# A change to a kernel

A Trainium2 kernel in raw Bass. Each change is traced through the code before it is run; then its result is given, and at the end why.

## The inputs

From the reference program:

~~~python
D_MODEL = 1024
BATCH = 1
SEQ = 1024
DEPTH = 1
DEC_BATCH = 1
DEC_SEQ = 64
PAST_LEN = 1024
CHUNK = 64
Q_BLOCK = 128
H_A = 8
DH_A = 64
H_B = 4
DH_B = 64
DV_B = 2 * DH_B
W_A = H_A * DH_A
W_B = H_B * DV_B
D_FF = 2816
CONV_W = 3
EPS = 1e-6
LAYER_IDX = 1
LAMBDA_INIT = 0.8 - 0.6 * math.exp(-0.3 * (LAYER_IDX - 1))
ALIBI_SLOPES = np.array([2.0 ** (-8.0 * (i + 1) / H_B) for i in range(H_B)], dtype=np.float32)
SPLIT_POINTS = [W_A, 2 * W_A, 3 * W_A, 3 * W_A + H_A,
                3 * W_A + H_A + W_B, 3 * W_A + H_A + 2 * W_B, 3 * W_A + H_A + 3 * W_B,
                3 * W_A + H_A + 3 * W_B + D_MODEL]
N_IN = 3 * W_A + H_A + 3 * W_B + 2 * D_MODEL
kernel_name = 'hybrid_fox_diff_convffn_stream_step'
_drawn_inputs = setup_inputs
def setup_inputs(seed: int = 0) -> dict:
    key = jax.random.key(seed)
    keys = jax.random.split(key, 28)
    def n(i, shape, scale):
        return scale * jax.random.normal(keys[i], shape, jnp.float32)
    return {
        'x_prompt': n(0, (BATCH, SEQ, D_MODEL), 1.0),
        'x_sample': n(1, (DEC_BATCH, DEC_SEQ, D_MODEL), 1.0),
        'cache_a_k': n(2, (DEC_BATCH, PAST_LEN, H_A, DH_A), 1.0),
        'cache_a_v': n(3, (DEC_BATCH, PAST_LEN, H_A, DH_A), 1.0),
        'cache_a_logf': jax.nn.log_sigmoid(2.0 + n(4, (DEC_BATCH, PAST_LEN, H_A), 1.0)),
        'cache_b_k': n(5, (DEC_BATCH, PAST_LEN, H_B, 2, DH_B), 1.0),
        'cache_b_v': n(6, (DEC_BATCH, PAST_LEN, H_B, DV_B), 1.0),
        'state_ffn_conv': n(7, (DEC_BATCH, CONV_W - 1, 2 * D_FF), 1.0),
        'g_attn': 1.0 + n(8, (D_MODEL,), 0.1),
        'w_in': n(9, (D_MODEL, N_IN), D_MODEL ** -0.5),
        'b_f': 2.0 + n(10, (H_A,), 0.5),
        'qn_a': 1.0 + n(11, (DH_A,), 0.1),
        'kn_a': 1.0 + n(12, (DH_A,), 0.1),
        'qn_b': 1.0 + n(13, (DH_B,), 0.1),
        'kn_b': 1.0 + n(14, (DH_B,), 0.1),
        'lambda_q1': n(15, (DH_B,), 0.1),
        'lambda_k1': n(16, (DH_B,), 0.1),
        'lambda_q2': n(17, (DH_B,), 0.1),
        'lambda_k2': n(18, (DH_B,), 0.1),
        'subln_b': 1.0 + n(19, (DV_B,), 0.1),
        'w_oa': n(20, (W_A, D_MODEL), W_A ** -0.5),
        'w_ob': n(21, (W_B, D_MODEL), W_B ** -0.5),
        'w_out': n(22, (D_MODEL, D_MODEL), D_MODEL ** -0.5),
        'g_ffn': 1.0 + n(23, (D_MODEL,), 0.1),
        'w_up': n(24, (D_MODEL, 2 * D_FF), D_MODEL ** -0.5),
        'conv_w': n(25, (CONV_W, 2 * D_FF), CONV_W ** -0.5),
        'conv_b': n(26, (2 * D_FF,), 0.01),
        'w_down': n(27, (D_FF, D_MODEL), D_FF ** -0.5),
    }
def setup_inputs(seed=0):
    import zlib
    import numpy as np
    out = dict(_drawn_inputs(seed))
    spreads = {}
    factors = {'cache_a_logf': 4.407, 'qn_a': 3.28, 'lambda_k2': 4.028, 'conv_b': 8.0}
    for name, (base, spread) in spreads.items():
        noise = np.random.default_rng([zlib.crc32(name.encode()), seed]).standard_normal(out[name].shape)
        drawn = base * np.exp(spread * noise) if base else spread * noise
        out[name] = __import__('jax').numpy.asarray(drawn.astype(out[name].dtype))
    for name, factor in factors.items():
        out[name] = (out[name] * factor).astype(out[name].dtype)
    return out
~~~

## The kernel

This version passes the check below. Parts that the changes do not touch are left out, as marked.

~~~python
import math
from contextlib import ExitStack
import numpy as np
import concourse.bass as bass
from concourse import mybir
F32 = mybir.dt.float32
F32R = mybir.dt.float32r
I32 = mybir.dt.int32
ALU = mybir.AluOpType
ACT = mybir.ActivationFunctionType
AX = mybir.AxisListType.X
P = 128
D = 1024
T_P = 1024
T_S = 64
T = T_P + T_S
PAST = 1024
KB = D // P
DH = 64
H_A = 8
# ... lines 21 to 26 left out
BIG = 2.0 ** 100
# ... lines 28 to 30 left out
Z_QB = 3 * W_A + H_A
Z_KB, Z_VB = Z_QB + W_B, Z_QB + 2 * W_B
Z_G = Z_QB + 3 * W_B
UNITS = 8
TILES = [7, 8, 6, 5, 4, 3, 2, 1, 0]
# ... lines 36 to 58 stand in the diff
             **{a: [("L", b)] for a, b in WEIGHTS_AFTER[nxt].items()}}
    pending = []
    plan = [("GS",)]
    def jobs(names):
        for n in names:
            if n == "SPLIT":
                plan.append((n,))
            elif n[0] == "/":
                plan.append(("HALF", n[1:]))
            else:
                plan.append(("J", n))
                plan.extend(then.get(n, []))
                pending.extend(later.get(n, []))
    def flush():
        plan.extend(pending)
        pending.clear()
    plan.append(("S", 7, 0))
# ... lines 76 to 82 stand in the diff
    for n, i in enumerate(TILES):
        after = TILES[n + 1] if n + 1 < NT else None
        g = gaps[i]
        plan.append(("T", i, 0))
        if after is not None:
            plan.append(("S", after, 0))
# ... lines 89 to 94 stand in the diff
            plan.append(("S", after, 1))
        jobs(g[1])
        if kind == "A":
            plan.append(("AV", i, 1))
            flush()
        elif after is not None:
            plan.append(("C", after))
    plan.append(("OFIN",))
    flush()
    jobs(end)
    assert not pending
    return plan
WEIGHTS_AFTER = {True: {"Q0": "K", "K0": "V", "V2": "G0", "G00": "G1"}, False: {"G00": "G1"}}
BLOCKS = {True: ["Q", "K", "V", "G0", "G1"], False: ["G0", "G1"]}
SLOT = {"FIRST": 0, "Q": 0, "K": 1, "V": 0, "G0": 0, "G1": 1}
def plan_index(plan):
    job, s, grp = {}, {}, {}
# ... lines 112 to 121 left out
def build(nc, ins, outs):
# ... lines 123 to 126 left out
    (y_p, y_s, p_ak, p_av, p_alogf, p_bk, p_bv, p_conv, s_ak, s_av, s_alogf, s_bk, s_bv, s_conv) = outs
    w_in_v = w_in.rearrange("(k p) n -> p k n", p=P)
    col = lambda a, t: a.rearrange("o (t p) (u h) d -> u (o p) t (h d)", t=t, h=2)
    def heads(a, tiles):
        if len(a.shape) == 5:
            return a.rearrange("o (t p) u m d -> u (o p) t (m d)", t=tiles)
        if a.shape[3] == P:
            return a.rearrange("o (t p) u d -> u (o p) t d", t=tiles)
        return a.rearrange("o (t p) (u h) d -> u (o p) t (h d)", t=tiles, h=2)
# ... lines 136 to 138 left out
    c_scr = nc.dram_tensor("c_scr", (2, H_A, T), F32).ap()
# ... lines 140 to 143 left out
    ident = sb("ident", [P, P])
# ... lines 145 to 166 left out
    banks = [pb(f"bank{i}", [P, 512]) for i in range(2)]
# ... lines 168 to 172 left out
    ring_d = [banks[0], banks[1], psO]
    three = [psS[:, 512 * c:512 * c + CHUNKS[c][1]] for c in range(3)]
    sb_n, _ = alloc(xact)
    xn = [sb_n("xn_hi", [P, KB, T], F32R), sb_n("xn_lo", [P, KB, T], F32R)]
    wraw = sb_n("wraw", [P, KB, P])
# ... lines 178 to 184 stand in the diff
    x_tm = sb1("x_tm", [P, NT, D])
    xT = sb1("xT", [P, KB, T])
    sq1 = [sb1(f"sq1_{i}", [P, T]) for i in range(2)]
# ... lines 188 to 194 stand in the diff
    clog_tm = sb1("clog_tm", [P, 8, H_A])
    clog = sb1("clog", [H_A, PAST])
    s1.close()
    s1b = ExitStack()
    sb1b, _ = alloc(s1b)
# ... lines 200 to 207 left out
    sb2, _ = alloc(s2)
    qs = [sb2(f"q_{'hl'[h]}", [P, T], F32R) for h in range(2)]
    ks = [sb2(f"k_{'hl'[h]}", [P, T], F32R) for h in range(2)]
    v_hl = sb2("v_hl", [P, NT, 2, P], F32R)
    kcs = [sb2(f"kc_{'hl'[h]}", [P, PAST], F32R) for h in range(2)]
    vc_hl = sb2("vc_hl", [P, 8, 2, P], F32R)
    zq, zk, zv = (sb2(n, [P, T]) for n in ("zq", "zk", "zv"))
# ... lines 215 to 226 stand in the diff
    s2.close()
    xact.close()
    s3 = ExitStack()
    sb3, _ = alloc(s3)
    wraw3 = [sb3(f"wraw3_{s}", [P, KB, P]) for s in range(2)]
# ... lines 232 to 278 left out
    S = {n: sem(n) for n in names}
    def wait(e, name, value):
        if isinstance(value, int) and value <= 0:
            return
        e.wait_ge(S[name], value)
    def hold(e, name, value, own):
        if isinstance(value, int) and value <= 0:
            return
        e.wait_ge(S[name], value)
        e.sem_inc(S[own], 1)
# ... lines 289 to 293 left out
    J1 = {n: i + 1 for i, n in enumerate(JOBS1)}
# ... lines 295 to 315 left out
    def _(sp):
        sp.dma_start(x_tm[:, 0:8, :], x_p.rearrange("o (t p) d -> (o p) t d", p=P)).then_inc(S["ld_x"], 16)
        sp.dma_start(x_tm[0:T_S, 8, :], x_s[0]).then_inc(S["ld_xs"], 16)
        def load_w(dst, b, src):
            wait(sp, "wl_d", b - 1)
            sp.dma_start(dst, src).then_inc(S["wraw_s"], 16)
        for n, c in enumerate([Z_F, Z_QA, Z_KA, Z_VA]):
            load_w(wraw[:], n + 1, w_in_v[:, :, c:c + P])
        def cols(base, first, u):
# ... lines 325 to 327 left out
            lo = base - first * P
# ... lines 329 to 340 left out
        wait(sp, "pj_f", J_PRO + 7 * J_UNIT + INDEX["B", False][0]["G12"])
# ... lines 342 to 356 left out
        base, f0 = 8, 0
        up = w_up.rearrange("(k p) (h j c) -> j h p k c", p=P, c=P, h=2)
        dn = w_down.rearrange("(k p) (i s c) -> i s p k c", p=P, c=P, s=2)
        for ng in GROUPS:
            with sp.Fori(0, ng) as i:
                for s in range(2):
                    sp.wait_ge(S["w3l"], i * 2 + (2 * base + s - 1))
                    sp.dma_start(wraw3[s][:], up[i + f0][s]).then_inc(S[f"w3_s{s}"], 16)
            base += ng
            with sp.Fori(0, 4) as i:
                for s in range(2):
                    sp.wait_ge(S["w3l"], i * 2 + (2 * base + s - 1))
                    sp.dma_start(wraw3[s][:, 0:ng, :], dn[i][s][:, f0:f0 + ng, :]).then_inc(S[f"w3_s{s}"], 16)
            base += 4
            f0 += ng
    @block.gpsimd
    def _(pool):
        pool.memset(ident[:], 0.0).then_inc(S["idt"], 1)
        pool.wait_ge(S["idt"], 1)
        pool.affine_select(out=ident[:], in_=ident[:], compare_op=ALU.not_equal, fill=1.0, base=0,
# ... lines 377 to 383 stand in the diff
        pool.memset(half_ones[DH:P, DH:P], 1.0 / DH).then_inc(S["cst"], 1)
        pool.wait_ge(S["cst"], 5)
        pool.memset(maskf[:], 0.0).then_inc(S["msk"], 1)
        pool.wait_ge(S["msk"], 1)
        pool.affine_select(out=maskf[:], in_=maskf[:], compare_op=ALU.is_ge, fill=BIG, base=0,
                           pattern=[[-1, P]], channel_multiplier=1).then_inc(S["msk"], 1)
# ... lines 390 to 394 left out
        for i, g in enumerate((qn_a, kn_a, qn_b, kn_b)):
            for h in range(2):
                pool.dma_start(small[DH * h:DH * h + DH, 1 + i:2 + i],
                               g.rearrange("(p a) -> p a", a=1)).then_inc(S["ld_small"], 16)
        pool.dma_start(sub_g, subln.rearrange("(p a) -> p a", a=1)).then_inc(S["ld_small"], 16)
        pool.dma_start(bf_t, b_f.rearrange("(p a) -> p a", a=1)).then_inc(S["ld_small"], 16)
        for i, l in enumerate((l_q1, l_k1, l_q2, l_k2)):
            pool.dma_start(lamv[:, i, :], l.rearrange("(a d) -> a d", a=1).broadcast_to([P, DH])).then_inc(S["ld_small"], 16)
        pool.dma_start(clog_tm[:], c_alogf.rearrange("o (t p) h -> (o p) t h", p=P)).then_inc(S["ld_clog"], 16)
# ... lines 404 to 409 stand in the diff
        pool.dma_start(c_scr[0, :, 0:T_P], csum[:, 0, 0:T_P]).then_inc(S["c_out"], 16)
        pool.dma_start(c_scr[1], csum[:, 1, :]).then_inc(S["c_out"], 16)
        pool.wait_ge(S["lfT_e"], 1)
        pool.dma_start(p_alogf.rearrange("o (t p) h -> (o p) t h", p=P), lf_tm[:, 0:8, :]).then_inc(S["lf_out"], 16)
        pool.dma_start(s_alogf[0], lf_tm[0:T_S, 8, :]).then_inc(S["lf_out"], 16)
# ... lines 415 to 450 stand in the diff
            for g in range(2):
# ... lines 452 to 457 stand in the diff
        units(pool, body)
        pool.wait_ge(S["pj_f"], J_PRO + 7 * J_UNIT + INDEX["B", False][0]["G12"])
        pool.wait_ge(S["st_o"], 16 * 7)
        pool.dma_start(o_all[:, 0:7, :], o_scr[0:7].rearrange("u p t -> p u t")).then_inc(S["ld_o0"], 16)
        pool.wait_ge(S["pj_d"], J_PRO + 7 * J_UNIT + INDEX["B", False][0]["OT2"])
# ... lines 463 to 486 left out
        with pool.Fori(0, 4) as i:
            for s in range(2):
                hold(pool, "yT_free", i * 6 + (3 * s + 6), "hold_pool")
                pool.dma_start(yp[i][s], y_tm[s][:, 0:8, :]).then_inc(S[f"y_o{s}"], 16)
                pool.dma_start(ys[i][s], y_tm[s][0:T_S, 8, :]).then_inc(S[f"y_o{s}"], 16)
        for name, value in (("lf_out", 32), ("st_v", 32 * 8), ("st_k", 32 * 8), ("edge_o", 32),
                            ("y_o0", 128), ("y_o1", 128)):
            pool.wait_ge(S[name], value)
    @block.tensor
    def _(pe):
        def mm(out, w, x, first, last, **kw):
            return pe.matmul(out, w, x, start=first, stop=last, **kw)
        def split_product(out, ws, xs, kblocks, tok, lo=0, hi=None):
# ... lines 500 to 534 left out
        for t in range(8):
            r = pe.transpose(psT[0:H_A, P * t:P * t + P], clog_tm[:, t, :], ident[:])
        r.then_inc(S["clT_f"], 1)
        def proj(bank, block_no, slot, c, lo, hi):
            if c == 0 and lo == 0:
                pe.wait_ge(S["wl_d"], block_no)
            c0, m = CHUNKS[c]
            return split_product(bank[:, 0:m], wsp[slot], xn, range(KB), slice(c0, c0 + m), lo, hi)
        def transposed(bank, src, tiles, tail_rows=T_S):
            for j, t in enumerate(tiles):
                n = T_S if t == 8 else P
                r = pe.transpose(bank[0:n, P * j:P * j + P], src[:, P * t:P * t + n], ident[:])
            return r
        def job(name, n, idx, base_of, U=None, lo=0, hi=None):
# ... lines 549 to 566 stand in the diff
            elif kind == "SS":
                pe.wait_ge(S["pj_d"], base_of("QK"[c] + "2"))
                if U is None and c == 0:
                    pe.wait_ge(S["cst"], 5)
                for t in range(NT):
                    m = T_S if t == 8 else P
                    r = mm(bank[0:m, 2 * t:2 * t + 2], (sqq, sqk)[c][:, P * t:P * t + m], half_ones[:, 0:P:DH], True, True)
            elif kind in ("NQ", "NK"):
                if name == "NQ0":
                    pe.wait_ge(S["rt_d"], 1 if U is None else U.u + 2)
                pe.sem_inc(S["hold_pe"], 1)
                for j, t in enumerate(TGROUPS[c]):
                    m = T_S if t == 8 else P
                    for h in range(2):
                        src = root[0:m, t, "QK".index(kind[1]), h:h + 1].broadcast_to([m, DH])
                        r = mm(bank[DH * h:DH * h + DH, P * j:P * j + m], src, ident[0:m, 0:m], True, True)
            elif kind == "VT":
                pe.wait_ge(S["pj_d"], base_of("V2"))
                r = transposed(bank, zv, TGROUPS[c])
            elif kind == "KT":
                pe.wait_ge(S["norm_d"], 1 if U is None else U.u + 2)
                r = transposed(bank, zk, TGROUPS[c])
# ... lines 589 to 595 stand in the diff
                else:
                    pe.wait_ge(S["of_d"], U.u - 3)
                for j, t in enumerate(TGROUPS[c]):
                    r = pe.transpose(bank[:, P * j:P * j + P], o_tm[:, t, :], ident[:])
            r.then_inc(S["pj_f"], 1)
        for it in PROLOGUE_PLAN:
            if isinstance(it, str):
                if it == "F0":
                    pe.wait_ge(S["wl_d"], 1)
                    for k in range(KB):
                        pe.wait_ge(S["xl_s"], k + 1)
                        for c in range(2):
                            r = proj(banks[c], 1, PROLOGUE_BLOCKS["F"][1], c, 3 * k, 3 * k + 3)
                            if k == KB - 1:
                                r.then_inc(S["pj_f"], 1)
# ... lines 611 to 618 left out
        def body(U):
            u = U.u
            begun = None
            for it in U.plan:
                if it[0] in ("HALF", "J"):
                    idx = U.job[it[1]]
                    lo, hi = (12 if it[1] == begun else 0), (12 if it[0] == "HALF" else None)
                    job(it[1], U.j0 + idx, idx, lambda name: U.j0 + U.job[name], U, lo, hi)
                    begun = it[1] if it[0] == "HALF" else None
                elif it[0] == "S":
                    i, m = it[1:]
                    s = U.s[i, m]
                    wait(pe, "s_d", U.s0 + (s - 1))
# ... lines 632 to 636 left out
                    if i == 8:
                        q0, parts = T - P, [(kcs, 0, 512, 0), (kcs, 512, 512, 512), (ks, T_P, T_S, T_P)]
                        if m == 0:
                            pe.wait_ge(S["kcl_d"], u * 2 + 2)
# ... lines 641 to 652 left out
                    r.then_inc(S["s_f"], 1)
                elif it[0] == "T":
                    i, m = it[1:]
                    g = U.g0 + U.grp[i, m]
                    if U.kind == "A":
                        pe.wait_ge(S["p_d"], U.s0 + U.s[i, m])
# ... lines 659 to 734 left out
        for gi, ng in enumerate(GROUPS):
# ... lines 736 to 762 left out
            def down(i):
                for s in range(2):
# ... lines 765 to 769 left out
                    if isinstance(i, int) and s == 0:
                        pe.wait_ge(S["edge_d"], 2 * FB)
                        for x in range(2):
                            pe.transpose(psT[0:4 * FB, 512 * x:512 * x + P],
                                         edges[:, 2 * x:2 * x + 2, :].rearrange("p r b -> p (r b)"),
                                         ident[:]).then_inc(S["edgeT_f"], 1)
# ... lines 776 to 779 left out
                    if final:
                        if s == 0:
                            pe.wait_ge(S["edgeT_e"], 2)
                        for part, out in enumerate((psT[:, 0:512], psT[:, 512:1024], psS[:, 0:512])):
# ... lines 784 to 787 left out
                            for j, t in enumerate(TGROUPS[part]):
                                n = T_S if t == 8 else P
                                r = pe.transpose(out[0:n, P * j:P * j + P], y_blk[s][:, P * t:P * t + n], ident[:])
# ... lines 791 to 796 left out
    @block.scalar
    def _(act):
        def copy(out, in_, **kw):
            return act.activation(out, in_, ACT.Copy, **kw)
        act.wait_ge(S["idt"], 2)
# ... lines 802 to 809 stand in the diff
                act.wait_ge(S[used_sem], used)
            return value
        for k in range(KB):
            for part, (a, b, src) in enumerate(((0, 512, psT[:, 0:512]), (512, 1024, psT[:, 512:1024]), (1024, T, psO[:, 0:T_S]))):
                act.wait_ge(S["xT_f"], 3 * k + part + 1)
# ... lines 815 to 821 left out
        def w_high(slot, number, sem_name=None, value=None):
            act.wait_ge(S["wraw_s"], number * 16)
            if sem_name:
                act.wait_ge(S[sem_name], value)
# ... lines 826 to 834 left out
        def evacuate(name, n, idx, base_of, U=None):
            bank = banks[(idx - 1) % 2]
            kind, c = name[:-1], int(name[-1])
            u = 0 if U is None else U.u + 1
            act.wait_ge(S["pj_f"], n)
# ... lines 840 to 846 left out
            elif kind in ("Q", "K"):
                z, q = (zq, sqq) if kind == "Q" else (zk, sqk)
                if c == 0:
                    if U is None:
                        act.wait_ge(S["x_out"], 16 * KB)
                        act.wait_ge(S["xl_s"], KB)
# ... lines 853 to 864 left out
            elif kind == "SS":
                r = copy(meansq[:, 0:8, c, :], bank[:, 0:16].rearrange("p (t h) -> p t h", h=2))
                r = copy(meansq[0:T_S, 8, c, :], bank[0:T_S, 16:18])
            elif kind in ("NQ", "NK"):
                t0, m = TGROUPS[c][0] * P, (3 * P if c < 2 else 2 * P + T_S)
                r = copy((sqq if kind == "NQ" else sqk)[:, t0:t0 + m], bank[:, 0:m])
            elif kind in ("VT", "KT"):
                dst = v_tm if kind == "VT" else k_tm
                if c == 0 and U is not None:
# ... lines 874 to 876 left out
                    else:
                        act.wait_ge(S["st_k"], U.u * 32 + 32)
                whole = 3 if c < 2 else 2
                r = copy(dst[:, 3 * c:3 * c + whole, :], bank[:, 0:whole * P].rearrange("p (t c) -> p t c", c=P))
                if c == 2:
# ... lines 882 to 888 stand in the diff
                if c == 0 and not U.nxt:
                    act.wait_ge(S[f"st_g{g}"], U.u * 16)
                if c == 0 and U.nxt and g == 1:
                    act.wait_ge(S["norm_d"], U.u + 2)
                r = act.activation(gate_st[g][:, tok], src, ACT.Tanh, scale=0.5)
            elif kind == "OT":
                if c == 0:
                    act.wait_ge(S["vcl_d"], U.u + 1)
                kw = {} if U.kind == "A" else {"scale": sub_g}
                whole = (3 if c < 2 else 2) * P
                r = copy(oT_st[:, 3 * P * c:3 * P * c + whole], bank[:, 0:whole], **kw)
                if c == 2:
                    r = copy(oT_st[:, T_P:T], bank[:, 2 * P + DH:3 * P], **kw)
            r.then_inc(S["pj_d"], 1)
        def norm_roots(U=None):
            act.wait_ge(S["pj_d"], J1["SS1"] if U is None else U.j0 + U.job["SS1"])
            if U is None:
                act.wait_ge(S["ms_pad"], 1)
            else:
                act.wait_ge(S["pj_f"], U.j0)
            act.activation(root[:], meansq[:], ACT.Sqrt, bias=eps_t).then_inc(S["sq_rt"], 1)
        def split_qkv(U=None):
            if U is None:
# ... lines 912 to 914 left out
                act.wait_ge(S["pj_d"], J1["VT2"])
                act.wait_ge(S["vpad"], 1)
            else:
                act.wait_ge(S["norm_d"], U.u + 2)
                act.wait_ge(S["s_f"], U.s0 + 18)
                act.wait_ge(S["av_f"], U.g0 + (18 if U.kind == "A" else 9))
                act.wait_ge(S["pj_d"], U.j0 + U.job["VT2"])
# ... lines 922 to 924 left out
        for it in PROLOGUE_PLAN:
            if isinstance(it, str):
                evacuate(it, J1[it], J1[it], lambda name: J1[name])
                if it == "V2":
                    act.wait_ge(S["lfT_f"], 1)
                    copy(lf_tm[:, 0:8, :], psO[:, 0:64].rearrange("p (t h) -> p t h", h=8))
                    copy(lf_tm[0:T_S, 8, :], psO[0:T_S, 64:72]).then_inc(S["lfT_e"], 1)
            elif it[0] == "FORGET":
                act.wait_ge(S["lam_v"], 3)
                act.activation(lamt[:, 130:132], lamt[:, 128:130], ACT.Exp).then_inc(S["lam_a"], 1)
                act.wait_ge(S["pj_d"], J1["F2"])
                act.activation(fa[:], fz[:], ACT.Abs).then_inc(S["fz_e"], 1)
# ... lines 937 to 949 left out
        def body(U):
            u = U.u
            for it in U.plan:
                if it[0] == "J":
                    idx = U.job[it[1]]
# ... lines 955 to 959 left out
                elif it[0] == "S":
                    i, m = it[1:]
                    n = keys_of(i)
                    act.wait_ge(S["s_d"], U.s0 + U.s[i, m])
# ... lines 964 to 975 left out
                elif it[0] == "AV":
# ... lines 977 to 979 left out
                    if U.kind == "A":
                        act.wait_ge(S["rd_d"], g)
                        part = o_tm[:, i, DH * m:DH * m + DH]
# ... lines 983 to 986 left out
                elif it[0] == "H":
                    name = it[1]
                    before = {"K": U.j0, "V": U.j0 + U.job.get("Q2", 0), "G0": U.j0 + U.job.get("V2", 0),
                              "G1": U.j0 + U.job.get("K2", 0), "FIRST": U.j0 + U.job["G02"]}[name]
                    w_high(SLOT[name], U.block(name), "pj_f", before)
                elif it[0] == "ROOT":
# ... lines 993 to 998 stand in the diff
        units(act, body)
        def w3_high(s, loaded, sem_name, value):
            act.wait_ge(S[f"w3_s{s}"], loaded)
            wait(act, sem_name, value)
            copy(wsp3[s][0][:], wraw3[s][:]).then_inc(S["w3h"], 1)
        last = J_PRO + 7 * J_UNIT
        w3_high(0, 32, "pj_f", last + INDEX["B", False][0]["G12"])
        w3_high(1, 32, "pj_f", last)
        act.wait_ge(S["st_o"], 128)
        act.wait_ge(S["st_v"], 256)
        act.wait_ge(S["st_k"], 256)
# ... lines 1010 to 1044 left out
        for gi, ng in enumerate(GROUPS):
            if gi:
                act.wait_ge(S["dn_f"], 24 * gi)
            with act.Fori(0, ng) as i:
                done = i * 6 + 6 * f0
                for h in range(2):
                    act.wait_ge(S["u_free"], i * 2 + (2 * f0 + h + 1))
                    copy(ub[h][:, T_P + 2:T_P + 4], state[:, i + (f0 + FB * h), :]).then_inc(S["state_d"], 1)
# ... lines 1053 to 1065 left out
                copy(gsp[0][:, i, T_P:T], ct[1][:, T_P + 2:TU - 2]).then_inc(S["gh_d"], 1)
# ... lines 1067 to 1073 left out
            def down(i):
                for s in range(2):
# ... lines 1076 to 1079 left out
                    if final:
                        wait(act, f"y_o{s}", i * 32)
                        for part in range(3):
                            act.wait_ge(S["yT_f"], i * 6 + (3 * s + part + 1))
                            bank = (psT[:, 0:512], psT[:, 512:1024], psS[:, 0:512])[part]
# ... lines 1085 to 1100 left out
    def _(dve):
# ... lines 1102 to 1104 left out
            ins.then_inc(S["dchain"], 1)
            dve.wait_ge(S["dchain"], chain[0])
        def high_of(t):
            return t.bitcast(F32)
        def rest(out, in_, high):
# ... lines 1110 to 1117 stand in the diff
            dve.tensor_tensor(sq1[k % 2][:], xT[:, k, :], xT[:, k, :], ALU.mult).then_inc(S["sq_d"], 1)
        dve.wait_ge(S["ld_small"], 16 * 14)
        dve.tensor_scalar(gq_a, gq_a, -DH ** -0.5, None, ALU.mult)
        dve.tensor_scalar(gq_b, gq_b, -DH ** -0.5, None, ALU.mult)
        dve.tensor_scalar(sub_g, sub_g, 1.0 - LAMBDA_INIT, None, ALU.mult).then_inc(S["small_d"], 1)
        dve.tensor_tensor(lamt[:, 0:DH], lamv[:, 0, :], lamv[:, 1, :], ALU.mult).then_inc(S["lam_v"], 1)
        dve.tensor_tensor(lamt[:, DH:2 * DH], lamv[:, 2, :], lamv[:, 3, :], ALU.mult).then_inc(S["lam_v"], 1)
# ... lines 1125 to 1132 left out
        def x_scaled(k):
            wait(dve, "xh_s", k - 1)
            dve.scalar_tensor_tensor(sq1[k % 2][:], xT[:, k, :], gain_attn[:, k:k + 1], rstd1[:],
                                     ALU.mult, ALU.mult).then_inc(S["xh_d"], 1)
        def x_low(k):
            dve.wait_ge(S["xh_s"], k + 1)
            rest(xn[1][:, k, :], sq1[k % 2][:], xn[0][:, k, :]).then_inc(S["xl_s"], 1)
# ... lines 1140 to 1143 left out
        for k in range(1, KB):
            if k >= 2:
                dve.wait_ge(S["xl_s"], k - 1)
# ... lines 1147 to 1150 left out
        def invert_roots(U=None):
            dve.wait_ge(S["sq_rt"], 1 if U is None else U.u + 2)
            dve.reciprocal(root[:], root[:]).then_inc(S["rt_d"], 1)
        def normalize(U=None):
            kind = "A" if U is None else U.next_kind
            for name, z, q, g in (("NQ2", zq, sqq, gq_a if kind == "A" else gq_b),
                                  ("NK2", zk, sqk, gk_a if kind == "A" else gk_b)):
                dve.wait_ge(S["pj_d"], J1[name] if U is None else U.j0 + U.job[name])
                r = dve.scalar_tensor_tensor(z[:], z[:], g, q[:], ALU.mult, ALU.mult)
            r.then_inc(S["norm_d"], 1)
        def split_qkv(U=None):
# ... lines 1162 to 1168 left out
        def cached_k_low(n, bank, c):
            dve.wait_ge(S["pj_d"], n)
            rest(kcs[1][:, 512 * c:512 * c + 512], bank[:], kcs[0][:, 512 * c:512 * c + 512]).then_inc(S["kcl_d"], 1)
        LINKS = 12
        for it in PROLOGUE_PLAN:
# ... lines 1174 to 1176 left out
            elif it[0] == "FORGET":
# ... lines 1178 to 1187 left out
                dve.tensor_tensor_scan(csum[:, 0, 0:T_P], fones[:, 0:T_P], logf[:, 0:T_P], 0.0,
                                       ALU.mult, ALU.add).then_inc(S["csum_d"], 1)
                dve.tensor_tensor_scan(csum[:, 1, 0:PAST], fones[:, 0:PAST], clog[:], 0.0,
                                       ALU.mult, ALU.add).then_inc(S["csum_d"], 1)
                dve.wait_ge(S["csum_d"], 2)
                dve.tensor_tensor_scan(csum[:, 1, PAST:T], fones[:, PAST:T], logf[:, T_P:T],
                                       csum[:, 1, PAST - 1:PAST], ALU.mult, ALU.add).then_inc(S["csum_d"], 1)
# ... lines 1195 to 1199 left out
            elif it[0] == "NORM":
                invert_roots()
            elif it[0] == "SCALE":
                normalize()
            elif it[0] == "SPLIT":
                split_qkv()
        def body(U):
            u = U.u
            links = 0 if U.kind == "A" else u * LINKS - 4 * LINKS
            n_link = 0
            order = [it for it in U.plan]
            for it in order:
                if it[0] == "J" and it[1][:2] == "KC":
                    idx = U.job[it[1]]
# ... lines 1214 to 1220 stand in the diff
                    dve.wait_ge(S["vch_d"], u + 1)
                    rest(vc_hl[:, :, 1, :], vc_raw, vc_hl[:, :, 0, :]).then_inc(S["vcl_d"], 1)
                elif it[0] == "S":
                    i, m = it[1:]
                    n = keys_of(i)
                    if U.kind == "A":
                        if (i, m) == (7, 0):
                            dve.wait_ge(S["ld_cum"], u * 64 + 64)
                        term = (cum_s if i == 8 else cum_p)[m][:, 0:n]
                    else:
                        term = dist[:, 0:T] if i == 8 else dist[:, T - n:T]
                    hold(dve, "s_f", U.s0 + U.s[i, m], "hold_dve")
                    dve.tensor_tensor_reduce(out=sc[m][:, 0:n], in0=psS[:, 0:n], in1=term, scale=1.0, scalar=3e38,
                                             op0=ALU.add, op1=ALU.min, accum_out=smin[:, m:m + 1]
                                             ).then_inc(S["s_d"], 1)
                elif it[0] == "C":
                    i, n = it[1], keys_of(it[1])
                    c = U.grp[i, 0]
                    dve.wait_ge(S["p_d"], U.s0 + U.s[i, 1])
                    dve.reciprocal(inv0[:, i:i + 1], den[:, 0:1])
                    dve.reciprocal(rden[:, 1:2], den[:, 1:2]).then_inc(S["dch"], 1)
                    n_link += 1
                    dve.wait_ge(S["dch"], links + n_link)
                    dve.scalar_tensor_tensor(rden[:, 0:1], rden[:, 1:2], neg_lam, den[:, 0:1],
                                             ALU.mult, ALU.mult).then_inc(S["rd_d"], 1)
                    dve.wait_ge(S["rd_d"], 72 + c + (u * 9 - 36))
                    dve.scalar_tensor_tensor(sc[0][:, 0:n], sc[1][:, 0:n], rden[:, 0:1], sc[0][:, 0:n],
                                             ALU.mult, ALU.add).then_inc(S["cb_d"], 1)
# ... lines 1249 to 1259 left out
                elif it[0] == "AV":
# ... lines 1261 to 1263 left out
                    if U.grp[i, m] == 1 and (not isinstance(u, int) or u > 0):
                        dve.wait_ge(S["pj_f"], U.j0)
                    w = DH if U.kind == "A" else P
                    dve.tensor_reduce(out=o_tm[:, i, w * m:w * m + w], in_=psO[:, 0:2 * w].rearrange("p (a d) -> p d a", a=2),
                                      axis=AX, op=ALU.add).then_inc(S["o_d"], 1)
                elif it[0] == "L":
                    w_low(SLOT[it[1]], U.block(it[1]))
                elif it[0] == "RD":
                    invert_roots(U)
                elif it[0] == "SCALE":
# ... lines 1274 to 1279 stand in the diff
                    dve.wait_ge(S["dch"], links + n_link + 1)
                    dve.tensor_tensor(rsub, rsub, inv0[:], ALU.mult).then_inc(S["dch"], 1)
                    n_link += 2
                    dve.wait_ge(S["dch"], links + n_link)
                    dve.tensor_tensor(o_tm[:], o_tm[:], rsub.rearrange("p (t a) -> p t a", a=1).broadcast_to([P, NT, P]),
                                      ALU.mult).then_inc(S["of_d"], 1)
            assert not U.nxt or n_link == (0 if U.kind == "A" else LINKS)
# ... lines 1287 to 1327 left out
        for k in range(KB):
            dve.wait_ge(S["x2h"], k + 1)
            dve.scalar_tensor_tensor(x2s[1][:, k, :], x1[:, k, :], gain_ffn[:, k:k + 1], high_of(x2s[0][:, k, :]),
                                     ALU.mult, ALU.subtract).then_inc(S["x2l"], 1)
# ... lines 1332 to 1339 left out
        for gi, ng in enumerate(GROUPS):
            with dve.Fori(0, ng) as i:
                for h in range(2):
# ... lines 1343 to 1355 left out
                    dve.scalar_tensor_tensor(ct[h][:], ub[h][:, 1:TU - 1], taps[1][:, bass.ds(b, 1)], ct[h][:],
                                             ALU.mult, ALU.add).then_inc(S["c1_d"], 1)
# ... lines 1358 to 1362 left out
                    dve.scalar_tensor_tensor(ct[h][:], ub[h][:, 0:TU - 2], taps[0][:, bass.ds(b, 1)], ct[h][:],
                                             ALU.mult, ALU.add).then_inc(S["u_free"], 1)
# ... lines 1365 to 1369 left out
                dve.tensor_tensor(ct[1][:], ct[0][:], ct[1][:], ALU.mult).then_inc(S["gm_d"], 1)
                dve.wait_ge(S["gh_d"], i + (f0 + 1))
                rest(gsp[1][:, i, 0:T_P], ct[1][:, 0:T_P], gsp[0][:, i, 0:T_P])
                rest(gsp[1][:, i, T_P:T], ct[1][:, T_P + 2:TU - 2], gsp[0][:, i, T_P:T]).then_inc(S["gl_free"], 1)
# ... lines 1374 to 1405 left out
def kernel(**inputs):
# ... lines 1407 to 1412 left out
    for name in _INS:
        a = _np.ascontiguousarray(inputs[name])
        arrays[f"in_{name}"] = a
        ins.append(nc.dram_tensor(f"in_{name}", a.shape, _mybir.dt.from_np(a.dtype), kind="ExternalInput").ap())
    for i, shape in enumerate(_OUTS):
        outs.append(nc.dram_tensor(f"out_{i}", shape, _mybir.dt.float32, kind="ExternalOutput").ap())
# ... lines 1419 to 1421 left out
~~~

## The check

Each version is built for the chip and then run in the instruction-level simulator with its race detector on. The run must end, and the outputs must be finite and agree with the reference within bounds. A version can fail by a data race, a semaphore race, a deadlock, NaN or inf, wrong values, a read of memory that it has not written, or a refusal by the build. The simulator fills memory that was never written with NaN and refuses most reads of bytes that still belong to an earlier tile. The race detector takes semaphore waits and drains, with what follows from them, as order. Queue order serves between TensorE's matmuls and transposes, except in the row-tile case below; on another engine it does not order a compute instruction's write after an earlier compute instruction's read, whatever the distance. It also counts as data races, when nothing orders them, two engines on one PSUM bank and 32-partition quadrant, reads included; two matmuls from different row tiles of one tiling mode into one bank and quadrant; and two Pool instructions in which different Q7 cores both read or both write the same 16 partitions, the cores being counted from each operand's start partition. A wait on an engine's compute instruction covers its earlier compute instructions. Most reads of SBUF or PSUM bytes last written under another tensor's name are refused, padding included.

## Change 1, to the kernel above

~~~diff
--- before.py
+++ after.py
@@ -36,23 +36,23 @@
 GROUPS = [6, 6, 5, 5]
 PASSES = [(0, 0), (0, 1), (1, 0)]
 PROLOGUE_PLAN = [("W", "F"), ("W", "Q"), "F0", "F1", "F2", ("FORGET",), ("W", "K"), "Q0", "Q1", "Q2", ("W", "V"),
-                 "K0", "K1", "K2", "SS0", "SS1", ("NORM",), "V0", "NQ0", "NQ1", "NQ2", "NK0", "NK1", "NK2", ("SCALE",),
-                 "V1", "KT0", "KT1", "KT2", "V2", "VT0", "VT1", "VT2", ("SPLIT",), "KC0", "KC1", ("WFIRST",)]
+                 "K0", "K1", "K2", "KC0", "KC1", "SS0", "SS1", ("NORM",), "V0", "NQ0", "NQ1", "NQ2", "NK0", "NK1", "NK2", ("SCALE",),
+                 "V1", "KT0", "KT1", "KT2", "V2", "VT0", "VT1", "VT2", ("SPLIT",), ("WFIRST",)]
 PROLOGUE_JOBS = [x for x in PROLOGUE_PLAN if isinstance(x, str)]
 PROLOGUE_BLOCKS = {"F": (1, 1), "Q": (2, 0), "K": (3, 1), "V": (4, 0)}
 def unit_plan(kind, nxt):
     if kind == "A":
         gaps = {-1: [["Q0"], ["Q1"]], 7: [["Q2"], ["SS0", "K0"]], 8: [["K1"], ["K2"]], 6: [["SS1", "V0"], ["V1"]],
                 5: [["V2"], ["NQ0", "NQ1"]], 4: [["VT0", "VT1"], ["VT2", "NQ2"]], 3: [["G00"], ["NK0", "NK1"]],
-                2: [["G01"], ["NK2"]], 1: [["G02"], ["KT0", "KT1"]], 0: [["G10"], ["KT2"]]}
+                2: [["G01"], ["NK2", "KC0"]], 1: [["G02"], ["KT0", "KT1"]], 0: [["G10"], ["KT2", "KC1"]]}
     elif nxt:
-        gaps = {-1: [["Q0"], ["Q1"]], 7: [["Q2"], ["K0"]], 8: [["SS0"], ["K1"]], 6: [["K2"], ["SS1", "V0"]],
+        gaps = {-1: [["Q0"], ["Q1"]], 7: [["Q2"], ["K0"]], 8: [["SS0", "KC0"], ["K1"]], 6: [["K2"], ["SS1", "V0"]],
                 5: [["V1"], ["V2"]], 4: [["VT0", "VT1"], ["VT2", "G00"]], 3: [["NQ0", "NQ1"], ["G01"]],
-                2: [["NQ2", "NK0"], ["G02"]], 1: [["NK1", "NK2"], ["G10"]], 0: [["KT0", "KT1"], ["KT2"]]}
+                2: [["NQ2", "NK0"], ["G02"]], 1: [["NK1", "NK2"], ["G10"]], 0: [["KT0", "KT1"], ["KT2", "KC1"]]}
     else:
         gaps = {-1: [["G00"], []], 7: [[], ["G01"]], 8: [["/G02"], ["G02"]], 6: [[], ["G10"]], 5: [[], ["G11"]],
                 4: [[], ["G12"]], 3: [[], []], 2: [[], []], 1: [[], []], 0: [[], []]}
-    end = ["SPLIT", "G11", "G12", "KC0", "KC1", "OT0", "OT1", "OT2"] if nxt else ["OT0", "OT1", "OT2"]
+    end = ["SPLIT", "G11", "G12", "OT0", "OT1", "OT2"] if nxt else ["OT0", "OT1", "OT2"]
     then = {"SS1": [("ROOT",)], "NK2": [], **({"G02": [("H", "FIRST")]} if nxt else {}),
             **{a: [("H", b)] for a, b in WEIGHTS_AFTER[nxt].items()}}
     later = {"SS1": [("RD",)], "NK2": [("SCALE",)], **({"G02": [("L", "FIRST")]} if nxt else {}),
@@ -76,7 +76,6 @@
     jobs(gaps[-1][0])
     plan.append(("S", 7, 1))
     jobs(gaps[-1][1])
-    plan.append(("VC",))
     flush()
     if kind == "B":
         plan.append(("C", 7))
@@ -89,6 +88,8 @@
         jobs(g[0])
         plan.append(("AV", i, 0))
         flush()
+        if i == TILES[0]:
+            plan.append(("VC",))
         if kind == "A":
             plan.append(("T", i, 1))
         if after is not None:
@@ -178,7 +179,6 @@
     wsp = [[sb_n(f"w_{'hl'[h]}{s}", [P, KB, P], F32R) for h in range(2)] for s in range(2)]
     ident_r = sb_n("ident_r", [P, P], F32R)
     mask_r = sb_n("mask_r", [P, P], F32R)
-    dist = sb_n("dist", [P, T])
     half_ones = sb_n("half_ones", [P, P])
     s1 = ExitStack()
     sb1, _ = alloc(s1)
@@ -188,7 +188,6 @@
     rstd1 = sb1("rstd1", [P, T])
     rows = sb1("rows", [44, 8, P])
     all_ones = sb1("all_ones", [P, P])
-    dist_i = sb1("dist_i", [P, T], I32)
     lamv = sb1("lamv", [P, 4, DH])
     lamt = sb1("lamt", [P, 2 * DH + 4])
     maskf = sb1("maskf", [P, P])
@@ -215,12 +214,14 @@
     sqq, sqk = (sb2(n, [P, T]) for n in ("sqq", "sqk"))
     v_tm = sb2("v_tm", [P, NT, P])
     k_tm = sb2("k_tm", [P, NT, P])
+    kc_tm = sb2("kc_tm", [P, 8, P])
     o_tm = sb2("o_tm", [P, NT, P])
     junk = sb2("junk", [P, P])
     sc = [sb2(f"sc{m}", [P, T]) for m in range(2)]
     pt = [sb2(f"pT_{'hl'[h]}", [P, NT, P], F32R) for h in range(2)]
     cum_p = [sb2(f"cum_p{m}", [P, T_P]) for m in range(2)]
     cum_s = [sb2(f"cum_s{m}", [P, T]) for m in range(2)]
+    dist, dist_i = cum_s[0][:], cum_s[1][:].bitcast(I32)
     vc_raw = sqk[:, 0:PAST].rearrange("p (t c) -> p t c", c=P)
     gate_st = [zv, sqq]
     oT_st = sqk
@@ -377,7 +378,6 @@
                            pattern=[[-1, P]], channel_multiplier=1).then_inc(S["idt"], 1)
         pool.memset(all_ones[:], 1.0 / D).then_inc(S["cst"], 1)
         pool.memset(eps_t, EPS).then_inc(S["cst"], 1)
-        pool.iota(dist_i[:], pattern=[[-1, T]], base=T - P, channel_multiplier=1).then_inc(S["dst"], 1)
         pool.memset(half_ones[:], 0.0).then_inc(S["cst"], 1)
         pool.wait_ge(S["cst"], 3)
         pool.memset(half_ones[0:DH, 0:DH], 1.0 / DH).then_inc(S["cst"], 1)
@@ -404,6 +404,22 @@
         for k in range(KB):
             pool.wait_ge(S["xT_e"], 3 * k + 3)
             pool.dma_start(x_scr[k], xT[:, k, :]).then_inc(S["x_out"], 16)
+        def store_kv(which, to, un, tile, count):
+            hold(pool, "pj_d", count, "hold_pool")
+            a, b = {("A", "v"): (p_av, s_av), ("A", "k"): (p_ak, s_ak),
+                    ("B", "v"): (p_bv, s_bv), ("B", "k"): (p_bk, s_bk)}[to, which]
+            pool.dma_start(heads(a, 8)[un], tile[:, 0:8, :]).then_inc(S["st_" + which], 16)
+            pool.dma_start(heads(b, 1)[un], tile[0:T_S, 8:9, :]).then_inc(S["st_" + which], 16)
+        def load_kc(to, un):
+            pool.dma_start(kc_tm[:], heads(c_ak if to == "A" else c_bk, 8)[un]).then_inc(S["ld_kc"], 16)
+        def load_cum(un):
+            for m in range(2):
+                cu = lambda a: c_scr[a].rearrange("(u m) t -> u m t", m=2)[un][m:m + 1, :]
+                pool.dma_start(cum_p[m][:], cu(0)[:, 0:T_P].broadcast_to([P, T_P])).then_inc(S["ld_cum"], 16)
+                pool.dma_start(cum_s[m][:], cu(1).broadcast_to([P, T])).then_inc(S["ld_cum"], 16)
+        pool.wait_ge(S["x_out"], 16 * KB)
+        pool.wait_ge(S["xl_s"], KB)
+        load_kc("A", 0)
         pool.wait_ge(S["fchain"], 1)
         pool.memset(fones[:], 1.0).then_inc(S["pool1"], 1)
         pool.wait_ge(S["csum_d"], 3)
@@ -415,36 +431,23 @@
         pool.wait_ge(S["x_out"], 16 * KB)
         pool.wait_ge(S["xl_s"], KB)
         pool.memset(v_tm[DH:P, 8, :], 0.0).then_inc(S["vpad"], 1)
-        def store_kv(which, to, un, tile, count):
-            hold(pool, "pj_d", count, "hold_pool")
-            a, b = {("A", "v"): (p_av, s_av), ("A", "k"): (p_ak, s_ak),
-                    ("B", "v"): (p_bv, s_bv), ("B", "k"): (p_bk, s_bk)}[to, which]
-            pool.dma_start(heads(a, 8)[un], tile[:, 0:8, :]).then_inc(S["st_" + which], 16)
-            pool.dma_start(heads(b, 1)[un], tile[0:T_S, 8:9, :]).then_inc(S["st_" + which], 16)
-        def load_kc(to, un, value):
-            hold(pool, "st_k", value, "hold_pool")
-            pool.dma_start(k_tm[:, 0:8, :], heads(c_ak if to == "A" else c_bk, 8)[un]).then_inc(S["ld_kc"], 16)
-        def load_cum(un):
-            for m in range(2):
-                cu = lambda a: c_scr[a].rearrange("(u m) t -> u m t", m=2)[un][m:m + 1, :]
-                pool.dma_start(cum_p[m][:], cu(0)[:, 0:T_P].broadcast_to([P, T_P])).then_inc(S["ld_cum"], 16)
-                pool.dma_start(cum_s[m][:], cu(1).broadcast_to([P, T])).then_inc(S["ld_cum"], 16)
+        store_kv("k", "A", 0, k_tm, J1["KT2"])
         store_kv("v", "A", 0, v_tm, J1["VT2"])
-        store_kv("k", "A", 0, k_tm, J1["KT2"])
-        load_kc("A", 0, 32)
         pool.wait_ge(S["c_out"], 32)
         load_cum(0)
         def body(U):
             u, loc = U.u, (U.u if U.kind == "A" else U.u - 4)
+            if U.nxt:
+                nk = U.next_kind
+                un = (0 if nk != U.kind else loc + 1)
+                hold(pool, "pj_f", U.j0, "hold_pool")
+                load_kc(nk, un)
             hold(pool, "st_o", u * 16, "hold_pool")
             hold(pool, "norm_d", u + 1, "hold_pool")
             pool.dma_start(vc_raw, heads(c_av if U.kind == "A" else c_bv, 8)[loc]).then_inc(S["ld_vc"], 16)
             if U.nxt:
-                nk = U.next_kind
-                un = (0 if nk != U.kind else loc + 1)
                 store_kv("v", nk, un, v_tm, U.j0 + U.job["VT2"])
                 store_kv("k", nk, un, k_tm, U.j0 + U.job["KT2"])
-                load_kc(nk, un, u * 32 + 64)
                 if nk == "A":
                     hold(pool, "s_d", U.s0 + 18, "hold_pool")
                     load_cum(un)
@@ -452,6 +455,9 @@
                 hold(pool, "pj_d", U.j0 + U.job[f"G{g}2"], "hold_pool")
                 pool.dma_start(gate_scr.rearrange("(u g) p t -> u g p t", g=2)[u][g], gate_st[g][:]
                                ).then_inc(S[f"st_g{g}"], 16)
+                if g == 0 and U.kind == "A" and U.next_kind == "B":
+                    pool.wait_ge(S["s_d"], U.s0 + 18)
+                    pool.iota(dist_i, pattern=[[-1, T]], base=T - P, channel_multiplier=1).then_inc(S["dst"], 1)
                 if g == 0 and U.nxt:
                     hold(pool, "pj_d", U.j0 + U.job["OT2"], "hold_pool")
                     pool.dma_start(o_scr[u], oT_st[:]).then_inc(S["st_o"], 16)
@@ -549,18 +555,15 @@
             bank = banks[(idx - 1) % 2]
             if lo == 0:
                 wait(pe, "pj_d", n - 2)
-                if U is not None and U.nxt:
-                    for x in range(2):
-                        if idx - 2 == U.job[f"KC{x}"]:
-                            pe.wait_ge(S["kcl_d"], U.u * 2 + (3 + x))
+                for x in range(2):
+                    if idx - 2 == (J1 if U is None else U.job).get(f"KC{x}"):
+                        pe.wait_ge(S["kcl_d"], (0 if U is None else U.u * 2 + 2) + x + 1)
             kind, c = name[:-1], int(name[-1])
             if kind in ("F", "Q", "K", "V", "G0", "G1"):
                 if U is None:
                     no, slot = PROLOGUE_BLOCKS[kind]
                 else:
                     no, slot = U.block(kind), SLOT[kind]
-                    if idx <= 2 and lo == 0:
-                        pe.wait_ge(S["kcl_d"], U.u * 2 + 2)
                 r = proj(bank, no, slot, c, lo, hi)
                 if hi is not None:
                     return
@@ -589,7 +592,7 @@
             elif kind == "KC":
                 pe.wait_ge(S["ld_kc"], 16 if U is None else U.u * 16 + 32)
                 for j in range(4):
-                    r = pe.transpose(bank[:, P * j:P * j + P], k_tm[:, 4 * c + j, :], ident[:])
+                    r = pe.transpose(bank[:, P * j:P * j + P], kc_tm[:, 4 * c + j, :], ident[:])
             elif kind == "OT":
                 if U.kind == "A":
                     pe.wait_ge(S["om_d"], U.g0 + 18)
@@ -802,8 +805,6 @@
         copy(ident_r[:], ident[:]).then_inc(S["idr"], 1)
         act.wait_ge(S["msk"], 2)
         copy(mask_r[:], maskf[:]).then_inc(S["idr"], 1)
-        act.wait_ge(S["dst"], 1)
-        act.activation(dist[:], dist_i[:], ACT.Abs).then_inc(S["dst_a"], 1)
         def split_w(value, used_sem, used):
             act.wait_ge(S["wraw_s"], value * 16)
             if used_sem:
@@ -882,7 +883,7 @@
                     r = copy(dst[0:T_S, 8, :], bank[0:T_S, 2 * P:3 * P])
             elif kind == "KC":
                 if U is not None:
-                    act.wait_ge(S["s_f"], U.s0 + 18)
+                    act.wait_ge(S["s_f"], U.s0 + U.s[8, 1])
                 r = copy(kcs[0][:, 512 * c:512 * c + 512], bank[:])
             elif kind in ("G0", "G1"):
                 g = int(kind[1])
@@ -993,6 +994,9 @@
                     norm_roots(U)
                 elif it[0] == "SPLIT":
                     split_qkv(U)
+                    if U.kind == "A" and U.next_kind == "B":
+                        act.wait_ge(S["dst"], 1)
+                        act.activation(dist, dist_i, ACT.Abs).then_inc(S["dst_a"], 1)
                 elif it[0] == "OFIN" and U.kind == "B":
                     act.wait_ge(S["om_d"], U.g0 + 9)
                     act.activation(rsub, sumsq, ACT.Sqrt, bias=eps_t, scale=1.0 / P).then_inc(S["rs_d"], 1)
@@ -1110,8 +1114,6 @@
             return dve.tensor_tensor(out, in_, high_of(high), ALU.subtract)
         dve.memset(one_t, 1.0)
         dve.memset(meansq[:, 8, :, :], 1.0).then_inc(S["ms_pad"], 1)
-        dve.wait_ge(S["dst_a"], 1)
-        dve.memset(dist[0:DH, T - DH:T], BIG).then_inc(S["dst_m"], 1)
         for k in range(KB):
             dve.wait_ge(S["xT_e"], 3 * k + 3)
             wait(dve, "ms_f", k - 1)
@@ -1214,7 +1216,7 @@
                     cached_k_low(U.j0 + idx, banks[(idx - 1) % 2], int(it[1][2]))
                 elif it[0] == "GS" and U.kind == "B":
                     dve.wait_ge(S["dst_m"], 1)
-                    dve.tensor_scalar(dist[:], dist[:], 0.25, None, ALU.mult).then_inc(S["dch"], 1)
+                    dve.tensor_scalar(dist, dist, 0.25, None, ALU.mult).then_inc(S["dch"], 1)
                     n_link += 1
                     dve.wait_ge(S["dch"], links + n_link)
                 elif it[0] == "VC":
@@ -1274,6 +1276,9 @@
                     normalize(U)
                 elif it[0] == "SPLIT":
                     split_qkv(U)
+                    if U.kind == "A" and U.next_kind == "B":
+                        dve.wait_ge(S["dst_a"], 1)
+                        dve.memset(dist[0:DH, T - DH:T], BIG).then_inc(S["dst_m"], 1)
                 elif it[0] == "OFIN" and U.kind == "B":
                     dve.wait_ge(S["rs_d"], u - 3)
                     dve.reciprocal(rsub, rsub).then_inc(S["dch"], 1)
~~~

### Trace

1. Hunks in diff order.
 - `PROLOGUE_PLAN` and `unit_plan`: KC0 and KC1 move earlier and leave `end`.
 - `VC` moves from before the tile loop to after `AV 7,0` and its flush.
 - `dist` leaves `xact`, `dist_i` leaves s1, and `kc_tm` [128,8,128] enters s2. `dist` and `dist_i` become views of `cum_s[0]` and `cum_s[1]`.
 - Pool: the early iota goes. The first `load_kc` moves up, the K store precedes the V store, the unit `load_kc` follows a hold on `pj_f`, and iota moves to the A-to-B unit.
 - PE: bank waits on `kcl_d` are rewritten, and KC reads `kc_tm`.
 - ACT: the early Abs goes. The KC evacuation waits on `s_f` for S(8,1), and Abs moves to SPLIT.
 - DVE: the BIG memset moves to SPLIT; GS uses the view.

2. Space. `xact` loses 4352 bytes per partition and s2 gains 4096, so the s2 peak falls by 256.

3. Who used the bytes of `kc_tm` before? In s2, from its base: qs and ks 17408, v_hl to 26624, kcs to 34816, vc_hl to 43008, the three z to 56064, sqq and sqk to 64768, v_tm to 69376, k_tm to 73984, kc_tm to 78080. In s1: x_tm to 36864, xT to 71680, sq1 to 80384. So `kc_tm` overlies sq1. The last sq1 reader is `x_low(7)`, which increments `xl_s` to 8 after `xh_s` covered ACT's read. Pool waits `pool.wait_ge(S["xl_s"], KB)` and for `x_out` before `load_kc`. The Trainium skill's DMA page says order comes from waiting on completion before issuing, and that is what is done here. The DMA fills all of `kc_tm`, so the transposes read no stale bytes.

4. Does shifting the later s2 tiles by 4096 collide with live s1 data? o_tm ends at 82688, junk 83200, sc 91904, pt 101120, cum_p 109312. The s1 tiles now end near 95776 (clog at 91680).

5. Does the early KC evacuation strike the FORGET buffers? kcs is at 26624 to 34816, and s1b lies in lines 200-207, left out. If fz, fa, logf, fones and csum start at the base they take 4·4352 + 8704 = 26112 bytes; a 288-byte lf_tm would make 26400. That ends below 26624. The layout itself is not printed, so this stays a residual risk, not a finding. x_tm in that range was consumed by transposes that ACT waited for through `xT_f`.

6. Prologue cycle? Pool's `load_kc` needs `x_out` (its own DMAs) and `xl_s` (DVE, before the plan). PE KC0 then waits `ld_kc` 16. SS0 is KC0+2 and waits `kcl_d` 1; SS1 waits 2. DVE reaches KC0 after FORGET, which needs Pool's fones memset; that follows `load_kc` without waiting on KC. The printed lines show no cycle.

7. Bank reuse in units. Old guards were `idx <= 2` and KC+2. The last two jobs of a unit are OT1 and OT2, as before, and those of the prologue are now VT1 and VT2; DVE reads none of these from banks through `cached_k_low`. In A, KC0 is followed by G02 then KT0, so KT0 waits `u*2+3`; KC1 is followed by G11, G12, so G12 waits `u*2+4`. In B, KC0, K1, K2: K2 waits; KC1 ends at G12 again. The prologue has 28 jobs and a unit with a successor 34, so bank parity across units is kept. The non-`nxt` unit gives `None`, never equal to `idx - 2`.

8. kcs overwritten while read? PE reads kcs only for i == 8. S order is (7,0), (7,1), (8,0), (8,1), so the wait is `U.s0 + 4`. In B, KC0 stands in gaps[8][0], after S(8,1) was planned in tile 7's iteration. DVE's low half follows `pj_d` from that ACT copy. S(8,0) waits `kcl_d` u*2+2, and next-unit increments give 3 and 4, so the count matches.

9. `kc_tm` reload: the hold on `pj_f` at U.j0 covers the previous unit's KC transposes. `ld_kc` is 16 in the prologue and then u*16+32. k_tm now holds only KT data; its next write waits `st_k` u*32+32, the previous stores. KT2 precedes VT2 in the prologue, so the swapped stores fit.

10. VC. vc_raw is sqk. K0, which writes sqk, is in gaps[7][1] for both kinds, after VC; Q2 uses sqq. So in plan order the split still stands ahead of K; the wait that would order ACT's write of sqk after DVE's read is in lines left out. Could PE need vc_hl before AV(7,0)? Tile 7 is a prompt tile and the cached V belongs to tile 8, next in TILES. The exact `vcl_d` wait on PE is in lines left out; a wait placed before tile 7's AV would make a cycle, but nothing printed puts it there.

11. `dist` in `cum_s`. At u = 3 Pool waits `s_d` ≥ s0+18, so DVE has finished every read of cum_s[0] and cum_s[1]; next_kind is B, so `load_cum` is not issued again. Iota writes cum_s[1], `dst` goes to 1, ACT writes cum_s[0], `dst_a`, DVE memsets the corner, `dst_m`, and GS waits `dst_m`. Each link is a wait. Can ACT hang on `dst` at SPLIT? Pool must first pass VT2, KT2 and G02 in `pj_d`; all stand before SPLIT in the plan, and all 18 S are done. The wait does not depend on OT2. The scale by 0.25 per B unit is as before, and iota's base and pattern are unchanged, so the values agree. Views keep the cum_s tensors, and the int32 view is 4-byte aligned. Iota on GPSIMD into SBUF is legal.

12. Weighing. No fault is certain on any schedule. The riskiest new accesses are the early kcs write (step 5) and the moved VC (step 10), each touching hidden lines. The largest new reuse, iota over cum_s[1], is closed by `pool.wait_ge(S["s_d"], U.s0 + 18)`. The forecast is that the version passes.

Verdict before the run: it passes the check (chance of passing: 77 in 100).

### Result

The version passed the check.

## Why change 1 passed

A near version failed with a data race:

~~~text
PsumBankConflict: PSUM bank conflict (core 0): PE WRITE(bank1) and the earlier DVE READ(bank1) both use PSUM bank 1, partitions 0-31, and nothing orders them: the earlier instruction is DVE instruction #45 and engine PE is only synchronized with DVE instructions through #43.
Prior Instruction I-9788 : DVE TensorTensor wait:S[pj_d]>=10 out=[dt.float32r@kc_l_set:[[1024, 128], [1, 512]]] in=[dt.float32@bank1_set:[[512, 128], [1, 512]], dt.float32@kc_h_set:[[1024, 128], [1, 512]]] op=AluOpType.subtract  update:S[kcl_d]++1
[cut]
~~~

From that version to this one:

~~~diff
--- before.py
+++ after.py
@@ -556,8 +556,7 @@
             if lo == 0:
                 wait(pe, "pj_d", n - 2)
-                if U is not None and U.nxt:
-                    for x in range(2):
-                        if idx - 2 == U.job[f"KC{x}"]:
-                            pe.wait_ge(S["kcl_d"], U.u * 2 + (3 + x))
+                for x in range(2):
+                    if idx - 2 == (J1 if U is None else U.job).get(f"KC{x}"):
+                        pe.wait_ge(S["kcl_d"], (0 if U is None else U.u * 2 + 2) + x + 1)
             kind, c = name[:-1], int(name[-1])
             if kind in ("F", "Q", "K", "V", "G0", "G1"):
@@ -566,6 +565,4 @@
                 else:
                     no, slot = U.block(kind), SLOT[kind]
-                    if idx <= 2 and lo == 0:
-                        pe.wait_ge(S["kcl_d"], U.u * 2 + 2)
                 r = proj(bank, no, slot, c, lo, hi)
                 if hi is not None:
~~~

The easiest place to break is the prologue's early `KC0`. Its two readers are ACT, which copies the bank and raises `pj_d`, and DVE, which subtracts in `cached_k_low` and raises `kcl_d`. By the plan `KC0` is job 10, so `(idx - 1) % 2` gives bank 1. `SS0` is job 12, the next user of bank 1. `wait(pe, "pj_d", n - 2)` asks only for `pj_d` 10, which ACT's copy meets and which says nothing of DVE.

The line that closes it is `if idx - 2 == (J1 if U is None else U.job).get(f"KC{x}"):`. It makes `SS0` wait for `kcl_d` 1 and `SS1` (13, after `KC1` at 11) for 2.

The near version guarded that wait with `if U is not None and U.nxt:`, so the prologue had none. Its message fits: the earlier reader waits `S[pj_d]>=10`, reads bank1, writes `kc_l_set` and updates `kcl_d`. The PE write is likely `SS0`; the printed message does not name it. The rule that two engines on one bank and quadrant need an order is in the check and in the Trainium skill's PSUM page, which calls such a collision a hardware error.

The trace in hindsight. The forecast was right. Step 6 decided it with "SS0 is KC0+2 and waits kcl_d 1; SS1 waits 2", though it used this to look for a cycle; step 7 carried the bank guards through both kinds of unit. Recounted: 28 prologue jobs, 34 per unit with a successor, `kc_tm` at 73984 to 78080 inside `sq1` at 71680 to 80384, clog ending at 95776.

Step 5's layout of s1b is a guess on left-out lines, and step 10's exact PE wait on `vcl_d` is left out too. The run settles both doubts in the simulator: no race on kcs and no cycle at `VC`.

To carry over. When a job whose PSUM bank has a second reader on another engine moves to an earlier place, find the next job on that bank in each plan, the prologue included. Check that it waits for the last reader's semaphore, not only for the first one's.
